# A change to a kernel

A Trainium2 kernel in Tile. Each change is traced through the code before it is run; then its result is given, and at the end why.

## The inputs

From the reference program:

~~~python
D_MODEL = 1024
BATCH = 1
SEQ = 1024
DEPTH = 2
MIX_WIDTH = D_MODEL
GM_GROUPS = 4
GM_CH = MIX_WIDTH // 2 // GM_GROUPS
GM_CHUNK = 128
GM_WIDTH = GM_GROUPS * GM_CH
ATT_HEADS = 8
ATT_HD = MIX_WIDTH // 2 // ATT_HEADS
ATT_WIDTH = ATT_HEADS * ATT_HD
DILATED_PATTERNS = ((128, 1), (512, 4), (2048, 16))
ATT_BLOCK = 128
DIL_PAD = ATT_BLOCK * 16
IN_EVEN = 2 * GM_WIDTH + 3 * ATT_WIDTH + MIX_WIDTH
RW_HEAD = 64
RW_HEADS = D_MODEL // RW_HEAD
RW_DECAY_LORA = 64
RW_AAA_LORA = 64
RMS_EPS = 1e-6
LNX_EPS = 64e-5
N_EVEN = (DEPTH + 1) // 2
N_ODD = DEPTH // 2
kernel_name = "hybrid_gmlp_dilated_alibi_rwkv7"
_first_inputs = setup_inputs
~~~

The reference program's inputs, by name, type and shape:

~~~text
x: float32 [1, 1024, 1024]
ln_even: float32 [1, 1024]
w_in_even: float32 [1, 1024, 3584]
gm_norm: float32 [1, 4, 128]
gm_ws: float32 [1, 4, 128, 128]
gm_b: float32 [1, 4, 128]
w_out_even: float32 [1, 1024, 1024]
ln_odd: float32 [1, 1024]
rw_mu: float32 [1, 6, 1024]
rw_wr: float32 [1, 1024, 1024]
rw_wk: float32 [1, 1024, 1024]
rw_wv: float32 [1, 1024, 1024]
rw_wg: float32 [1, 1024, 1024]
rw_w0: float32 [1, 1024]
rw_w1: float32 [1, 1024, 64]
rw_w2: float32 [1, 64, 1024]
rw_a0: float32 [1, 1024]
rw_a1: float32 [1, 1024, 64]
rw_a2: float32 [1, 64, 1024]
rw_kk: float32 [1, 1024]
rw_ka: float32 [1, 1024]
rw_rk: float32 [1, 16, 64]
rw_lnw: float32 [1, 1024]
rw_lnb: float32 [1, 1024]
rw_wo: float32 [1, 1024, 1024]
final_norm: float32 [1024]
~~~

## The kernel

This version passes the check below. Parts that the changes do not touch are left out, as marked.

~~~python
import math
from contextlib import ExitStack
import concourse.bass as bass
import concourse.tile as tile
from concourse import mybir
from concourse._compat import with_exitstack
F32 = mybir.dt.float32
F32R = mybir.dt.float32r
I32 = mybir.dt.int32
AF = mybir.ActivationFunctionType
OP = mybir.AluOpType
AX = mybir.AxisListType
S = 1024
D = 1024
P = 128
KT = D // P
NB = S // P
CB = 256
GW = 512
HD = 64
NHD = 16
NC = 16
CH = 64
EPS = 1e-6
BIG = 1e30
C0 = math.exp(-0.5)
MAN = {mybir.EngineType.PE, mybir.EngineType.DVE, mybir.EngineType.Activation}
ENG = {mybir.EngineType.PE, mybir.EngineType.DVE, mybir.EngineType.Activation, mybir.EngineType.Pool}
N4 = 34
LQ = 3
SQ = 5
GELU0 = math.sqrt(2.0 / math.pi)
GELU1 = 0.044715 * GELU0
NY = 4
NA = 6
NT = 4
XD = 6
GR = 9
FT = ((("BK", 3), ("BK", 3), ("BK", 3)), (("Nt", 1), ("tm", 1), ("FX", 1)), (("UV", 3), ("UV", 3), ("UV", 3)))
N2 = 7
EVEN_PLAN = (
# ... lines 42 to 60 stand in the diff
        yield name, int(tok[len(name):])
def bc(ap, n, p=P):
    return bass.AP(tensor=ap.tensor, offset=ap.offset, ap=[[0, p], [1, n]])
class Ctx:
    def s4(self, shape, dtype, name):
        return self.p4.tile(shape, dtype, name=name, tag="s4", bufs=N4)
    def s2(self, shape, dtype, name):
        return self.p2.tile(shape, dtype, name=name, tag="s2", bufs=N2)
    def bA(self, shape, name):
        return self.ps.tile(shape, F32, name=name, tag="bA", bufs=3)
    def bB(self, shape, name):
        return self.ps.tile(shape, F32, name=name, tag="bB", bufs=1)
    def bC(self, shape, name):
        return self.ps.tile(shape, F32, name=name, tag="bC", bufs=2)
    def bD(self, shape, name):
        return self.ps.tile(shape, F32, name=name, tag="bD", bufs=1)
def split(g, raw, shape, name, sub):
    nc = g.nc
    hi, lo = g.s4(shape, F32R, name + "h"), g.s4(shape, F32R, name + "l")
    nc.scalar.activation(hi, raw, AF.Copy)
    sub.tensor_tensor(lo, raw, hi.bitcast(F32), OP.subtract)
    return hi, lo
def load_half(g, w, c0, i):
    raw = g.s4([P, 4, CB], F32, "wraw")
    g.nc.sync.dma_start(raw, w[i * 512:(i + 1) * 512, c0:c0 + CB].rearrange("(k p) c -> p k c", p=P))
    return raw
def split_wk(g, raws, sub=None):
    return [split(g, raw, [P, 4, CB], "w", sub or (g.nc.vector if i else g.nc.gpsimd)) for i, raw in enumerate(raws)]
def wk(t):
    return (lambda k: t[k // 4][0][:, k % 4, :]), (lambda k: t[k // 4][1][:, k % 4, :])
def load_wk(g, w, c0, sub=None):
    return wk(split_wk(g, [load_half(g, w, c0, i) for i in range(2)], sub))
def load_m(g, w, c0, i):
    raw = g.s4([P, KT, P], F32, "wraw")
    g.nc.sync.dma_start(raw, w[:, c0 + i * P:c0 + (i + 1) * P].rearrange("(k p) c -> p k c", p=P))
    return raw
def split_wm(g, raws, sub=None):
    return [split(g, raw, [P, KT, P], "w", sub or (g.nc.vector if i else g.nc.gpsimd)) for i, raw in enumerate(raws)]
def wm(t):
    return (lambda k, m: t[m][0][:, k, :]), (lambda k, m: t[m][1][:, k, :])
def load_wm(g, w, c0):
    return wm(split_wm(g, [load_m(g, w, c0, i) for i in range(2)]))
def mm3(nc, ps, ah, al, bh, bl):
    n = 0
    for k in range(KT):
        for a, b in ((ah, bh), (ah, bl), (al, bh)):
            nc.tensor.matmul(ps, a(k), b(k), start=(n == 0), stop=(n == 3 * KT - 1))
            n += 1
def token_major(g, x, w, evac, fs=(0, 1)):
    tokens_major(g, x, ((w, evac),), fs)
def tokens_major(g, x, parts, fs=(0, 1), ahead=lambda b, i: None):
    ps = [None] * len(parts)
    for b in range(4 * fs[0], 4 * fs[-1] + 4):
        sl = slice((b % 4) * P, (b % 4 + 1) * P)
        for i, ((wh, wl), evac) in enumerate(parts):
            if b % 2 == 0:
                ps[i] = g.bA([P, 2, CB], "pj")
            ahead(b, i)
            mm3(g.nc, ps[i][:, b % 2, :], lambda k: x[0][k // 2, b // 4][:, k % 2, sl],
                lambda k: x[1][k // 2, b // 4][:, k % 2, sl], wh, wl)
            if b % 2:
                evac(b // 2, ps[i])
def chan_major(g, x, w, evac, fs=(0, 1)):
    wh, wl = w
    for f in fs:
        for m in range(2):
            ps = g.bA([P, 512], "pj")
            mm3(g.nc, ps, lambda k: wh(k, m), lambda k: wl(k, m),
                lambda k: x[0][k // 2, f][:, k % 2, 0:512], lambda k: x[1][k // 2, f][:, k % 2, 0:512])
            evac(m, f, ps)
def rstd(g, ss, scale, eps, n):
    nc = g.nc
    v = g.sm.tile([P, n], F32, name=f"rv{n}")
    nc.vector.tensor_scalar(v, ss, scale, eps, op0=OP.mult, op1=OP.add)
    s = g.sm.tile([P, n], F32, name=f"rs{n}")
    nc.scalar.activation(s, v, AF.Sqrt)
    r = g.sm.tile([P, n], F32, name=f"rr{n}")
    nc.vector.reciprocal(r, s)
    t = g.sm.tile([P, n], F32, name=f"rt{n}")
    nc.vector.tensor_tensor(t, r, r, OP.mult)
# ... lines 141 to 161 left out
def even_layer(g, a):
# ... lines 163 to 179 left out
    def scale(b, n=1):
        for i in range(n):
            sl = slice(i * D // n, (i + 1) * D // n)
            nc.vector.scalar_tensor_tensor(xt[b][:, sl], xt[b][:, sl], rs[b], lnb[:, sl], op0=OP.mult, op1=OP.mult)
    def transposed(b, qs=(0, 1)):
        sl = slice((b % 4) * P, (b % 4 + 1) * P)
# ... lines 186 to 194 left out
    def ev_v(c):
        def f(b2, ps):
# ... lines 197 to 202 left out
            for i in range(2):
                nc.sync.dma_start(g.dv_d[2 * c + i][:, 2 * b2:2 * b2 + 2],
                                  vt[:, :, 2 * i:2 * i + 2].bitcast(F32).rearrange("p j h e d -> p j h (e d)"))
        return f
    def ev_qk(c, dram, scale):
        def fn(m, f, ps):
# ... lines 209 to 212 left out
            sl = slice(f * 512, (f + 1) * 512)
# ... lines 214 to 217 left out
    def ev_va(c):
        st["va"] = [g.s4([P, 4, CB], F32, "va") for _ in range(2)]
        def fn(b2, ps):
            v = st["va"][b2 // 2][:, 2 * (b2 % 2):2 * (b2 % 2) + 2, :]
# ... lines 222 to 287 left out
    plan = list(order(EVEN_PLAN))
# ... lines 289 to 312 left out
    with g.tc.manual_schedule(engines=MAN):
# ... lines 314 to 316 left out
        for q in range(2):
            t += split_wk(g, wr[0][q:q + 1], nc.vector)
            if q:
                st1 = stat(1)
            transposed(0, (q,))
        w0.append((wk(t), ev_v(0)))
        st1()
# ... lines 324 to 342 left out
    for kind, c in plan:
# ... lines 344 to 355 left out
        for p in list(obs):
# ... lines 357 to 359 left out
def gmlp_consts(g, a):
# ... lines 361 to 367 left out
    for gi in range(4):
        nc.gpsimd.affine_select(ws[:, gi, :], ws[:, gi, :], pattern=[[-1, P]], compare_op=OP.is_ge,
                                fill=0.0, base=0, channel_multiplier=1)
# ... lines 371 to 376 left out
def bias_tiles(g):
    nc, tc = g.nc, g.tc
    with tc.tile_pool(name="bias", bufs=1, reuse_waits="tile") as bp:
        di = bp.tile([P, S], I32, name="di")
        nc.gpsimd.iota(di, pattern=[[-1, S]], base=896, channel_multiplier=1)
# ... lines 382 to 398 left out
        ve.tensor_scalar(t, dist, 0.0, None, op0=OP.is_ge)
# ... lines 400 to 409 left out
class Attention:
# ... lines 411 to 416 left out
    def head(self, h):
# ... lines 418 to 421 left out
        rh, rl = slice(r0, r0 + HD), slice(HD - r0, P - r0)
# ... lines 423 to 488 left out
        for f in range(2):
# ... lines 490 to 493 left out
            sl = slice(f * 512, (f + 1) * 512)
            nc.vector.tensor_tensor(ob[:, sl], ob[:, sl], rb.rearrange("p j t -> p (j t)"), OP.mult)
        return ob
def even_out(g, a, hT):
# ... lines 498 to 500 left out
    with tc.tile_pool(name="e3", bufs=2, reuse_waits="tile") as pool:
# ... lines 502 to 506 left out
        for b in range(NB):
# ... lines 508 to 515 left out
            for c2 in range(2):
# ... lines 517 to 520 left out
                cs = slice(c2 * 512, (c2 + 1) * 512)
# ... lines 522 to 535 left out
def odd_params(g, a):
# ... lines 537 to 560 left out
    g.smask = g.s2([P, 8, CH], F32, "smask")
# ... lines 562 to 573 left out
def lora(g, hT, wt, TH, UA):
    nc = g.nc
    for f in range(2):
# ... lines 577 to 589 left out
        sl = slice(f * 512, (f + 1) * 512)
# ... lines 591 to 626 left out
class Prep:
# ... lines 628 to 646 left out
    def __call__(self, p, f, pk):
        g, nc, pool = self.g, self.g.nc, self.pool
        sl = slice(f * 512, (f + 1) * 512)
        kk, rk = g.pr[:, 8, p:p + 1], g.pr[:, 10, p:p + 1]
        c3 = lambda t: t.rearrange("p (c t) -> p c t", t=CH)
# ... lines 652 to 669 left out
        nc.gpsimd.tensor_copy(g.EC[:, p, f * 8:(f + 1) * 8, None], E3[:, :, CH - 1:CH])
        AR = pool.tile([P, 8, 2, CH], F32, name="AR", bufs=2)
        BK = pool.tile([P, 8, 2, CH], F32, name="BK", bufs=2)
        nc.vector.scalar_tensor_tensor(AR[:, :, 0, 1:CH], c3(ks)[:, :, 1:CH], kk, E3[:, :, 0:CH - 1],
# ... lines 674 to 695 left out
def odd_layer(g, a, hT, wt, out):
# ... lines 697 to 708 left out
    def ev_v(c):
        def fn(b2, ps):
            t = g.s2([P, 2, 2, CB // 2], F32, "rt")
            for j in range(2):
                nc.scalar.activation(t[:, j].rearrange("p e (q d) -> p e q d", d=CH),
                                     ps[:, j].rearrange("p (q e d) -> p e q d", e=2, d=CH), AF.Copy)
                nc.sync.dma_start(g.v_d[(2 * b2 + j) * P:(2 * b2 + j + 1) * P, :, c * P:(c + 1) * P], t[:, j])
# ... lines 716 to 797 left out
        g.nc.scalar.dma_start(g.sg_d[n % KT, :, f * 512:(f + 1) * 512], t)
    def pieces(self):
        for n in range(2 * KT):
            ps = self.g.bA([P, 512], "pj")
            for k in range(KT):
                self.mm(n, ps, k)
                if k == KT - 1:
                    self.finish(n, ps)
                yield
def norms(g):
    nc = g.nc
    g.rn = rn = g.consts.tile([P, NB, 32], F32, name="rn")
    for c2 in range(2):
        for e in range(2):
            for b in range(2):
                l0 = ((2 * e + b) * 2 + c2) * 8
                src = bass.AP(tensor=g.ss_d.tensor, offset=g.ss_d.offset + e * KT * S + c2 * 64 + 32 * b,
                              ap=[[S, 8], [128, NB], [1, 32]])
                nc.sync.dma_start(rn[l0:l0 + 8], src)
    nc.vector.tensor_scalar(rn[0:64], rn[0:64], 1e-24, None, op0=OP.max)
    nc.vector.reciprocal(rn[0:64], rn[0:64])
    nc.vector.tensor_copy(rn[64:128], rn[0:64])
class Rwkv:
    def __init__(self, g, pool):
        nc = g.nc
        self.g, self.pool = g, pool
        self.T = {}
        self.rings = {}
        X = self.ring("X", 0, 1, [P, 2, KT, CH])
        for e in range(2):
            nc.gpsimd.memset(X[32 + 64 * e:64 + 64 * e, :, :, 0:32], 0.0)
        self.Ws = pool.tile([P, KT, CH], F32, name="Ws")
    def ring(self, name, c, n, shape):
        k = name, c % n
        if k not in self.rings:
            self.rings[k] = self.g.s4(shape, F32, name)
        return self.rings[k]
    def load(self, c):
        g, nc = self.g, self.g.nc
        A = self.ring("A", c, NA, [P, KT, 2, CH])
        nc.sync.dma_start(A, g.A_d[:, c])
        BK = self.pool.tile([P, KT, 2, CH], F32, name="BK", bufs=3)
        nc.sync.dma_start(BK, g.BK_d[:, c])
        self.T[c] = dict(A=A, BK=BK)
    def load_uv(self, c):
        g, nc, pool = self.g, self.g.nc, self.pool
        UV = pool.tile([P, 2, KT, CH], F32, name="UV", bufs=3)
        v = g.v_d[c * CH:(c + 1) * CH]
        for e in range(2):
            r = 64 - 64 * e
            nc.sync.dma_start(UV[r:r + 64, e].rearrange("t q d -> t (q d)"), v[:, e])
        self.T[c]["UV"] = UV
    def scores(self, c, qq):
        g, nc, t = self.g, self.g.nc, self.T[c]
        A, BK = t["A"], t["BK"]
        if qq == 0:
            t["MY"] = self.ring("MY", c, NY, [P, NHD, CH])
        pm = self.pm[:, :, qq]
        for i in range(4):
            q = 4 * qq + i
            for j in range(2):
                for e in range(2):
                    r, o = slice(64 * e, 64 * e + 64), slice(64 * (e ^ j), 64 * (e ^ j) + 64)
                    nc.tensor.matmul(pm[o, e, i], BK[r, q, e ^ j], A[r, q, 1], start=True, stop=True)
        nc.scalar.activation(t["MY"].rearrange("p (e q) t -> p e q t", e=2)[:, :, 4 * qq:4 * qq + 4], pm, AF.Copy)
    def alphas(self, c):
        g, nc, t = self.g, self.g.nc, self.T[c]
        M = self.ring("M", c // 2, 2, [P, 2, KT, CH])
        t["AK"] = AK = self.ring("AK", c // 2, 3, [P, 2, KT, CH])[:, c % 2]
        pa, pk = g.bC([P, KT, CH], "pt"), g.bC([P, KT, CH], "pt")
        for q in range(KT):
            for e in range(2):
                r = slice(64 * e, 64 * e + 64)
                nc.tensor.matmul(pa[r, q], t["A"][r, q, 0], t["BK"][r, q, e], start=True, stop=True)
            for e in range(2):
                r, o = slice(64 * e, 64 * e + 64), slice(64 - 64 * e, 128 - 64 * e)
                nc.tensor.matmul(pk[o, q], t["BK"][r, q, 1 - e], t["A"][r, q, 0], start=True, stop=True)
        nc.scalar.activation(M[:, c % 2], pa, AF.Copy)
        nc.scalar.activation(AK, pk, AF.Copy)
    def store_M(self, b2):
# ... lines 878 to 884 stand in the diff
        if c < NC - 1:
            v = BK.rearrange("p q j t -> p q (j t)")
            g.nc.gpsimd.tensor_tensor(v, v, g.EC[:, :, c:c + 1].to_broadcast([P, KT, P]), OP.mult)
    def transposed(self, c):
        g, nc = self.g, self.g.nc
        if c < NC - 1:
            BK = self.T[c]["BK"]
            self.T[c]["BKT"] = BKT = self.ring("BKT", c, NT, [P, KT, P])
            for q in range(2):
                pt = g.bC([P, 4, P], "pt")
# ... lines 895 to 907 stand in the diff
        g, nc, pool = self.g, self.g.nc, self.pool
        Nf = pool.tile([P, 1056], F32, name="Nt", bufs=1)
        Nt = Nf[:, 0:1024].rearrange("p (t s) -> p t s", s=32)
        m = g.MA_d[b2]
        for par in range(2):
            nc.sync.dma_start(Nf[64 * par:64 * par + 64, 0:1024], m.rearrange("k c q t s -> (k c q) (t s)"))
        self.T[2 * b2]["Nt"] = Nf, Nt
    def inverse_p(self, b2):
        g, nc, pool = self.g, self.g.nc, self.pool
        Xf = pool.tile([P, 544], F32, name="xm", bufs=1)
        nc.gpsimd.memset(Xf, 0.0)
        DN = pool.tile([P, 2, 4, 8, 8], F32, name="DN", bufs=1)
        D, Nd = DN[:, 0], DN[:, 1]
        nc.gpsimd.memset(D, 0.0)
        nc.gpsimd.tensor_copy(D.rearrange("p k c t -> p k (c t)")[:, :, 0:64:9],
                              g.rn[:, b2].rearrange("p (k t) -> p k t", t=8))
        self.blank = Xf, D, Nd
    def inverse_a(self, b2):
        g, nc, pool = self.g, self.g.nc, self.pool
        Nf, Nt = self.T[2 * b2]["Nt"]
        Xf, D, Nd = self.blank
        X = Xf[:, 0:512].rearrange("p (c t) -> p c t", t=32)
        r = g.rn[:, b2].rearrange("p (k t) -> p k t", t=8)
        nc.vector.tensor_tensor(Nd, Nf.rearrange("p (k z) -> p k z", z=264)[:, :, 0:256]
                                .rearrange("p k (t s) -> p k t s", s=32)[:, :, :, 0:8],
                                r[:, :, :, None].to_broadcast([P, 4, 8, 8]), OP.mult)
        self.T[2 * b2]["inv"] = Nt, X, D, Nd, Xf
        self.diag(D, Nd, 1, 5)
    def diag(self, D, Nd, t0, t1):
        nc = self.g.nc
        for t in range(t0, t1):
            tv = self.tmp()[:, :4 * t * t].rearrange("p (k c s) -> p k c s", k=4, c=t)
            nc.vector.tensor_tensor(tv, D[:, :, 0:t, 0:t], Nd[:, :, t, 0:t][:, :, None, :].to_broadcast([P, 4, t, t]),
                                    OP.mult)
            nc.vector.tensor_reduce(D[:, :, 0:t, t], tv, AX.X, OP.add)
    def inverse_d(self, b2):
        nc = self.g.nc
        Nt, X, D, Nd, Xf = self.T[2 * b2]["inv"]
        self.diag(D, Nd, 5, 8)
        Xd = Xf.rearrange("p (k z) -> p k z", z=136)[:, :, 0:128].rearrange("p k (c t) -> p k c t", t=32)
        for par in range(2):
            h = slice(64 * par, 64 * par + 64)
            nc.vector.tensor_copy(Xd[h, :, :, 0:8], D[h, :, par:8:2])
        nc.vector.tensor_copy(Nd, D.rearrange("p k c t -> p k t c"))
        self.rows = (s for i in range(1, 4) for s in self.inverse_b(b2, i))
    def inverse_b(self, b2, i):
        g, nc = self.g, self.g.nc
        Nt, X, _, D = self.T[2 * b2]["inv"][:4]
        n, k = 4 * i, 8 * i
        R = g.sm.tile([P, 12, 8], F32, name="R", bufs=1)
        step = 1024 // (n * k)
        for r0 in range(0, 8, step):
            r1 = min(8, r0 + step)
            sh = [P, r1 - r0, n, k]
            tv = self.tmp()[:, :(r1 - r0) * n * k].rearrange("p (r c s) -> p r c s", c=n, s=k)
            nc.vector.tensor_tensor(tv, Nt[:, k + r0:k + r1, 0:k][:, :, None].to_broadcast(sh),
                                    X[:, 0:n, 0:k][:, None].to_broadcast(sh), OP.mult)
            nc.vector.tensor_reduce(R.rearrange("p c r -> p r c")[:, r0:r1, 0:n], tv, AX.X, OP.add)
            yield
        tv = self.tmp()[:, :8 * n * 8].rearrange("p (c t s) -> p c t s", t=8, s=8)
        nc.vector.tensor_tensor(tv, D[:, i][:, None].to_broadcast([P, n, 8, 8]),
                                R[:, 0:n][:, :, None].to_broadcast([P, n, 8, 8]), OP.mult)
        nc.vector.tensor_reduce(X[:, 0:n, k:k + 8], tv, AX.X, OP.add)
        yield
    def inverse_c(self, b2):
        X, xd = self.T[2 * b2]["inv"][1], self.g.XT_d[b2]
        for par in range(2):
            self.g.nc.sync.dma_start(xd[:, :, :, :, par].rearrange("k c q a t -> (k c q) a t"),
                                     X[64 * par:64 * par + 64])
    def load_X(self, b2):
        X, xd = self.ring("X", b2, 1, None), self.g.XT_d[b2]
        for k in range(4):
            b = k % 2
            self.g.nc.sync.dma_start(X[32 * k:32 * k + 32, :, :, 32 * b:32 * b + 32].rearrange("p c q t -> p (c q) t"),
                                     xd[k].rearrange("c q a e t -> (a e) (c q) t"))
    def merge_x(self, b2):
        nc, X = self.g.nc, self.ring("X", b2, 1, None)
        self.T[2 * b2]["mg"] = mg = self.pool.tile([P, 2, KT, 32], F32, name="rt", bufs=2)
        nc.vector.transpose(mg.rearrange("p c q t -> p (c q) t"), X.rearrange("p c q t -> p (c q) t")[:, :, 0:32])
    def merge_a(self, b2):
        g, nc = self.g, self.g.nc
        X, M = self.ring("X", b2, 1, None), self.ring("M", b2, 2, None)
        pt = g.bC([P, 2, KT, 32], "pt")
        self.T[2 * b2]["mh"] = mh = self.pool.tile([P, 2, KT, 32], F32, name="rt", bufs=2)
        for c in range(2):
            for q in range(KT):
                for e in range(2):
                    r, o = slice(64 * e + 32, 64 * e + 64), slice(64 * e, 64 * e + 32)
                    nc.tensor.matmul(pt[o, c, q], M[r, c, q, 0:32], X[r, c, q, 32:64], start=True, stop=True)
        for e in range(2):
            o = slice(64 * e, 64 * e + 32)
            nc.scalar.activation(mh[o], pt[o], AF.Copy)
    def merge_b(self, b2):
        g, nc = self.g, self.g.nc
        X, mg, mh = self.ring("X", b2, 1, None), self.T[2 * b2]["mg"], self.T[2 * b2]["mh"]
        pt = g.bC([P, 2, KT, 32], "pt")
        for c in range(2):
            for q in range(KT):
                for e in range(2):
                    o = slice(64 * e, 64 * e + 32)
                    nc.tensor.matmul(pt[o, c, q], mg[o, c, q], mh[o, c, q], start=True, stop=True)
        for e in range(2):
            o = slice(64 * e, 64 * e + 32)
            nc.scalar.activation(X[o, :, :, 32:64], pt[o], AF.Copy)
    def Wkeys(self, c):
        g, nc, t = self.g, self.g.nc, self.T[c]
        self.pw = pw = g.bA([P, KT, CH], "ch")
        for q in range(KT):
            for e in range(2):
                o, r = slice(64 * e, 64 * e + 64), slice(64 - 64 * e, 128 - 64 * e)
                nc.tensor.matmul(pw[o, q], t["AK"][r, q], t["UV"][r, e, q], start=q == 0, stop=False)
            yield
    def W(self, c):
        g, nc, t = self.g, self.g.nc, self.T[c]
        rest = self.Ystate(c - 1) if c else iter(())
        for q in range(KT):
            for e in range(2):
                o = slice(64 * e, 64 * e + 64)
                nc.tensor.matmul(self.pw[o, q], t["A"][o, q, 0], t["S"][o, q],
                                 start=False, stop=q == KT - 1)
            next(rest, None)
        nc.scalar.activation(self.Ws, self.pw, AF.Copy)
        next(rest, None)
    def U(self, c):
        g, nc, t = self.g, self.g.nc, self.T[c]
        X = self.ring("X", c // 2, 1, None)
        pu = g.bA([P, KT, CH], "ch")
        rest = self.Wkeys(c + 1) if c < NC - 1 else iter(())
        for q in range(KT):
            for e in range(2):
                o = slice(64 * e, 64 * e + 64)
                nc.tensor.matmul(pu[o, q], X[o, c % 2, q], self.Ws[o, q], start=True, stop=True)
            next(rest, None)
        for e in range(2):
            o = slice(64 * e, 64 * e + 64)
            nc.scalar.activation(t["UV"][o, e], pu[o], AF.Copy)
    def new_S(self, c):
        S = self.pool.tile([P, KT, CH], F32, name="S", bufs=3)
        self.T[c]["S"] = S
        return S
    def keep(self, c):
        g = self.g
        if c < NC - 1:
            S = self.new_S(c + 1)
            g.nc.gpsimd.tensor_tensor(S, self.T[c]["S"], g.EC[:, :, c:c + 1].to_broadcast([P, KT, CH]), OP.mult)
    def state(self, c):
        g, nc, t = self.g, self.g.nc, self.T[c]
        if c < NC - 1:
            pd = g.bA([P, KT, CH], "ch")
            for q in range(KT):
                for e in range(2):
                    r = slice(64 * e, 64 * e + 64)
                    nc.tensor.matmul(pd[r, q], t["BKT"][:, q, r], t["UV"][:, e, q], start=True, stop=True)
            S = self.T[c + 1]["S"]
            nc.vector.tensor_tensor(S, pd, S, OP.add)
    def Yout(self, c):
        g, nc, t = self.g, self.g.nc, self.T[c]
        self.py = g.bD([P, KT, CH], "py")
        for q in range(KT):
            for e in range(2):
                nc.tensor.matmul(self.py[64 - 64 * e:128 - 64 * e, q], t["MY"][:, 8 * e + q], t["UV"][:, e, q],
                                 start=q == 0, stop=False)
    def Ystate(self, c):
        g, nc, t = self.g, self.g.nc, self.T[c]
        py, Y = self.py, self.Y
        for q in range(KT):
            for e in range(2):
                r, o = slice(64 * e, 64 * e + 64), slice(64 - 64 * e, 128 - 64 * e)
                nc.tensor.matmul(py[o, q], t["A"][r, q, 1], t["S"][r, q], start=False, stop=q == KT - 1)
            if q < KT - 1:
                yield
        yield
# ... lines 1080 to 1086 stand in the diff
        def zs(i):
            nc.gpsimd.memset(self.new_S(0), 0.0)
        self.pm = g.bB([P, 2, 2, 4, CH], "pm")
        ops = dict(L=gate.load, wx=gate.split, xl=gate.load_x, ld=self.load,
                   g=lambda i: [next(gate.rest, None) for _ in range(i)],
# ... lines 1092 to 1098 stand in the diff
    def ops(self, b, gate):
        c = 2 * b
        return dict(
            U=lambda i: self.U(c + i), st=lambda i: self.state(c + i), keep=lambda i: self.keep(c + i),
            W=lambda i: self.W(c + i), sc=lambda i: self.scores(c + 4 + i // 2, i % 2),
            al=lambda i: self.alphas(c + 4 + i), sM=lambda i: self.store_M(b + 2 + i),
            lM=lambda i: self.load_M(b + 2 + i), ip=lambda i: self.inverse_p(b + 2 + i),
            ia=lambda i: self.inverse_a(b + 2 + i),
            ie=lambda i: self.inverse_d(b + 2 + i), ib=lambda i: [next(self.rows, None) for _ in range(i)],
            ic=lambda i: self.inverse_c(b + 1 + i), lX=lambda i: self.load_X(b + 1 + i),
# ... lines 1109 to 1115 stand in the diff
            gx=lambda i: b + KT + i < 2 * KT and gate.split(b + KT + i),
            Yd=lambda i: self.store_Y(b + i))
    def new_Y(self):
        self.Y = self.pool.tile([P, 2, KT, CH], F32, name="Y", bufs=1)
    def step(self, b, gate):
        self.new_Y()
        ops = self.ops(b, gate)
        for name, i in order(SCAN_STEP):
            ops[name](i)
    def end(self, gate, o):
        g = self.g
        ops = self.ops(NB - 2, gate)
        def store_Y(i):
            self.store_Y(NB - 2 + i)
            if i == 0:
                self.new_Y()
        self.new_Y()
        ops.update(Yd=store_Y, S=lambda i: o.setup_norm() if i else o.setup(), Sb=lambda i: o.bonus(), Lr=o.load, Ls=o.split, Fl=o.operands, Fm=o.centre, Fv=o.variance, Fy=o.scaled,
                   Ft=o.gated, Fs=o.parts, Pl=o.residual, p=o.project, Pn=o.norm, Po=o.store)
        for name, i in order(SCAN_END):
            ops[name](i)
class Out:
    def __init__(self, g, a, out, pool):
        self.g, self.a, self.out, self.pool = g, a, out, pool
        self.raw, self.w, self.T = {}, {}, {}
        self.rest = self.pieces()
    def setup(self):
        g, a, nc = self.g, self.a, self.g.nc
        self.lnw = g.s4([P, D], F32, "lnw")
        nc.sync.dma_start(self.lnw, bc(a["rw_lnw"], D))
        self.bor = g.s4([NHD, S], F32, "bor")
        nc.sync.dma_start(self.bor, g.bo_d.rearrange("e q s -> (e q) s"))
    def setup_norm(self):
        g = self.g
        self.fn = g.s4([P, D], F32, "fn")
        fn = self.a["final_norm"]
        g.nc.sync.dma_start(self.fn, bass.AP(tensor=fn.tensor, offset=fn.offset, ap=[[0, P], [1, D]]))
        self.junk = g.s4([P, D], F32, "junk")
    def bonus(self):
        g, nc = self.g, self.g.nc
        self.bon = g.sm.tile([P, NB, NHD], F32, name="bon", bufs=1)
        pt = g.bC([P, NB, NHD], "pt")
        for b in range(NB):
            nc.tensor.transpose(pt[:, b], self.bor[:, b * P:(b + 1) * P], g.ident[0:NHD, 0:NHD])
        nc.scalar.activation(self.bon, pt, AF.Copy)
    def load(self, j):
        g, c, i = self.g, j // 2, j % 2
        self.raw[j] = raw = g.s4([P, 4, CB], F32, "wraw")
        src = self.a["rw_wo"][0][i * 512:(i + 1) * 512, c * CB:(c + 1) * CB]
        g.nc.sync.dma_start(raw, src.rearrange("(k p) c -> p k c", p=P))
    def split(self, j):
        nc = self.g.nc
        self.w[j] = split(self.g, self.raw.pop(j), [P, 4, CB], "w", nc.vector if j % 3 == 0 else nc.gpsimd)
    def operands(self, b):
        g, nc = self.g, self.g.nc
        t = self.T.setdefault(b, {})
        Y, vt, t["sq"] = [self.pool.tile([P, 1056 if k == "Nt" else 1024], F32, name=k, bufs=n)[:, 0:1024]
                          .rearrange("p (h d) -> p h d", d=CH) for k, n in FT[b % len(FT)]]
        nc.sync.dma_start(Y, g.Y_d[b])
        nc.sync.dma_start(vt.rearrange("p h d -> p (h d)"), g.v_d[b * P:(b + 1) * P].rearrange("t e c -> t (e c)"))
        sg = g.s4([P, KT, P], F32, "sg")
        nc.sync.dma_start(sg, g.sg_d[:, :, b * P:(b + 1) * P].rearrange("q p t -> p q t"))
        t.update(Y=Y, v=vt, sg=sg)
    def centre(self, b):
        g, nc, t = self.g, self.g.nc, self.T[b]
        Y = t["Y"]
        mu = g.sm.tile([P, NHD], F32, name="gmu")
        nc.vector.tensor_reduce(mu, Y, AX.X, OP.add)
        nc.vector.tensor_scalar(mu, mu, 1.0 / CH, None, op0=OP.mult)
        nc.gpsimd.tensor_tensor(Y, Y, mu[:, :, None].to_broadcast([P, NHD, CH]), OP.subtract)
        nc.scalar.activation(t["sq"], Y, AF.Square)
    def variance(self, b):
        g, nc, t = self.g, self.g.nc, self.T[b]
        var = g.sm.tile([P, NHD], F32, name="gvar")
        nc.vector.tensor_reduce(var, t["sq"], AX.X, OP.add)
        t["rs"] = rstd(g, var, 1.0 / CH, 64e-5, NHD)
        vt = t["v"]
        nc.gpsimd.tensor_tensor(vt, vt, self.bon[:, b][:, :, None].to_broadcast([P, NHD, CH]), OP.mult)
    def scaled(self, b):
        nc, t = self.g.nc, self.T[b]
        Y = t["Y"]
        nc.vector.tensor_tensor(Y, Y, t["rs"][:, :, None].to_broadcast([P, NHD, CH]), OP.mult)
        Yv = Y.rearrange("p (e q) d -> p e q d", e=2)
        nc.gpsimd.tensor_tensor(Yv, Yv, self.lnw.rearrange("p (q e d) -> p e q d", e=2, d=CH), OP.mult)
        y2 = t["sq"].rearrange("p (q e) d -> p q e d", e=2)
        nc.gpsimd.tensor_tensor(y2.rearrange("p q e d -> p e q d"), Yv, t["v"].rearrange("p (e q) d -> p e q d", e=2), OP.add)
    def gated(self, b):
        g, nc, t = self.g, self.g.nc, self.T[b]
# ... lines 1204 to 1212 left out
    def parts(self, b):
        t = self.T[b]
        t["yh"], t["yl"] = split(self.g, t["sg"], [P, KT, P], "y", self.g.nc.gpsimd)
    def residual(self, b):
        self.T.setdefault(b, {})["x1"] = x1 = self.g.s4([P, D], F32, "x1")
        self.g.nc.sync.dma_start(x1, self.g.x1_d[b])
    def pieces(self):
        g, nc = self.g, self.g.nc
        for b in range(NB):
            t = self.T.setdefault(b, {})
# ... lines 1223 to 1237 left out
    def norm(self, b):
        g, nc = self.g, self.g.nc
        x1 = self.T[b]["x1"]
# ... lines 1241 to 1244 left out
    def store(self, b):
        self.g.nc.sync.dma_start(self.out[0, b * P:(b + 1) * P, :], self.T[b]["x1"])
@with_exitstack
def build(ctx, tc, a, out):
# ... lines 1249 to 1254 left out
    g.sm = ctx.enter_context(tc.tile_pool(name="small", bufs=2))
    g.p4 = pool(name="p4")
    g.p2s = ctx.enter_context(ExitStack())
    g.p2 = g.p2s.enter_context(tc.tile_pool(bufs=1, name="p2", side="right"))
# ... lines 1259 to 1261 left out
    nc.gpsimd.iota(jp, pattern=[[1, P]], base=0, channel_multiplier=-1)
# ... lines 1263 to 1273 left out
    g.A_d = dram.tile([P, NC, KT, 2, CH], F32, name="A_d")
    g.BK_d = dram.tile([P, NC, KT, 2, CH], F32, name="BK_d")
# ... lines 1276 to 1279 left out
    g.MA_d = [dram.tile([4, 2, KT, 32, 32], F32, name=f"MA_{b}") for b in range(NB)]
    g.XT_d = [dram.tile([4, 2, KT, 16, 2, 32], F32, name=f"XT_{b}") for b in range(NB)]
    g.Y_d = [dram.tile([P, NHD, CH], F32, name=f"Y_{b}") for b in range(NB)]
# ... lines 1283 to 1303 left out
~~~

## The check

Each version is built for the chip and then run in the instruction-level simulator with its race detector on. The run must end, and the outputs must be finite and agree with the reference within bounds. A version can fail by a data race, a semaphore race, a deadlock, NaN or inf, wrong values, a read of memory that it has not written, or a refusal by the build. The simulator fills memory that was never written with NaN and refuses most reads of bytes that still belong to an earlier tile. Tile gives a tile its slot at its first write; tiles of one tag take their slots in the order in which the code first writes them, while other ready work may be reordered; a deadlock over slots is found when the kernel is built.

## Change 1, to the kernel above

~~~diff
--- before.py
+++ after.py
@@ -42,19 +42,19 @@
     "q0 k0 h0 z2 h1 q1 h2 k1 h3 va0 s0 h4 u0 h5 z3 h6 z0 h7 va1 s1 u1 z1")
 SCAN_START = (
     "g4 L2 g4 L4 L3 g7 al0 al1 sM0 ip0 wx2 g2 sc0 L7 g2 sc1 dec0 L9 uv0 ld2 g3 wx3 sc2 g2 wx4 sc3 dec1 g2 lM0 T0 "
-    "ld3 L6 g4 msk0 ia0 L5 g2 al2 wx5 g2 sc4 T1 ld4 g3 al3 sM1 ie0 sc5 dec2 g3 wx6 ib8 sc6 g2 sc7 dec3 uv1 T2 zs0 "
-    "g3 ic0 g4 wx7 msk1 ip1 lM1 lX0 keep0 g4 T3 g5 L8 mx0 xl0 V0 ma0 g2 wx8 xl1 ia1 msk2 g2 xl2 mb0 ie1 W0 ld5 "
-    "msk3 g2 xl3 ib3")
+    "ld3 L6 g4 mA0 mY0 ia0 L5 g2 al2 wx5 g2 sc4 T1 ld4 g3 al3 sM1 ie0 sc5 dec2 g3 wx6 ib8 sc6 g2 sc7 dec3 uv1 T2 "
+    "zs0 g3 ic0 g4 wx7 mA1 mY1 ip1 lM1 lX0 keep0 g4 T3 g5 L8 mx0 xl0 V0 uv2 ma0 g2 wx8 xl1 ia1 mA2 g2 xl2 mb0 ie1 "
+    "W0 ld5 mA3 g2 xl3 ib3")
 SCAN_STEP = (
-    "U0 al0 ib2 st0 al1 sM0 uv0 Y0 keep1 ib1 W1 sc0 ib1 U1 uv1 ld6 st1 sc1 ib1 ic0 dec0 Y1 lM0 W2 keep2 ip0 lX0 "
-    "gx1 sc2 Yd0 T0 msk0 g2 ia0 sc3 g2 mx0 ma0 ie0 g2 dec1 T1 mb0 msk1 g3 ib3 ld7 gl2")
+    "U0 al0 ib2 st0 al1 Y0 uv1 keep1 mA0 mA1 W1 sM0 sc0 ib3 ld6 U1 sc1 g1 mY0 mY1 ic0 st1 dec0 lM0 Y1 g1 W2 keep2 "
+    "ip0 lX0 gx1 uv2 sc2 Yd0 T0 g1 sc3 ia0 ld7 mx0 ma0 dec1 ie0 g2 mb0 g2 T1 g2 ib3 gl2")
 SCAN_END = (
-    "Lr1 S0 Fl0 uv0 U0 g1 Fm0 ib2 Lr5 Lr2 st0 Y0 keep1 g1 ib1 W1 Lr6 uv1 ib1 Lr7 Ls5 U1 ib1 ic0 Ls2 gx1 lX0 Ls7 "
-    "st1 Sb0 Y1 Ls1 Ls6 Fv0 W2 keep2 Fl1 mx0 g4 ma0 g2 mb0 Yd0 Lr0 g2 Pl1 U2 Fm1 Fy0 st2 Fv1 Lr4 Lr3 Fy1 Y2 W3 "
-    "Ls0 Ft0 Ls3 U3 Fs0 Y3 R3 Ft1 Pl0 Ls4 Fl2 Fl3 Fm2 Pl7 Fm3 Fv2 Pl3 Fs1 p5 p3 Fy2 Fv3 p4 Fy3 p2 p5 p27 Fl4 S1 "
-    "Ft2 Pl4 p2 Pl2 Fl5 Fs2 Pl6 p6 Fm4 Yd1 p5 Fm5 Fv4 Fy4 Ft3 p11 p16 Fs3 Fv5 Fy5 p3 p2 Pn1 Ft4 Pn0 Fs4 p4 p21 "
-    "Fl7 Fl6 Fm6 Fm7 Pl5 Fv6 Ft5 p12 p2 Fs5 Fy6 Fv7 p30 Fy7 Po1 Pn2 Pn4 p13 Po2 Ft6 Fs6 Pn3 p14 Ft7 Po0 Po4 p13 "
-    "Fs7 p3 p27 Pn5 Pn6 p26 Po6 Po5 Pn7 Po3 Po7")
+    "Lr1 S0 Fl0 U0 ib2 g1 Fm0 Lr5 Lr2 st0 Y0 keep1 mY0 mY1 g1 W1 ib3 Lr6 uv1 Lr7 Ls5 U1 ic0 Ls2 gx1 lX0 Ls7 st1 "
+    "Sb0 Y1 Ls1 Ls6 Fv0 W2 keep2 Fl1 mx0 g4 ma0 g2 mb0 Yd0 Lr0 g2 Pl1 U2 Fm1 Fy0 st2 Fv1 Lr4 Lr3 Fy1 Y2 W3 Ls0 "
+    "Ft0 Ls3 U3 Fs0 Y3 R3 Ft1 Pl0 Ls4 Fl2 Fl3 Fm2 Pl7 Fm3 Fv2 Pl3 Fs1 p5 p3 Fy2 Fv3 p4 Fy3 p2 p5 p27 Fl4 S1 Ft2 "
+    "Pl4 p2 Pl2 Fl5 Fs2 Pl6 p6 Fm4 Yd1 p5 Fm5 Fv4 Fy4 Ft3 p11 p16 Fs3 Fv5 Fy5 p3 p2 Pn1 Ft4 Pn0 Fs4 p4 p21 Fl7 "
+    "Fl6 Fm6 Fm7 Pl5 Fv6 Ft5 p12 p2 Fs5 Fy6 Fv7 p30 Fy7 Po1 Pn2 Pn4 p13 Po2 Ft6 Fs6 Pn3 p14 Ft7 Po0 Po4 p13 Fs7 "
+    "p3 p27 Pn5 Pn6 p26 Po6 Po5 Pn7 Po3 Po7")
 def order(text):
     for tok in text.split():
         name = tok.rstrip("0123456789")
@@ -878,7 +878,7 @@
         M = self.ring("M", b2, 2, None)
         for k in range(4):
             b = k % 2
-            self.g.nc.scalar.dma_start(self.g.MA_d[b2][k].rearrange("c q t s -> t (c q) s"),
+            self.g.nc.sync.dma_start(self.g.MA_d[b2][k].rearrange("c q t s -> t (c q) s"),
                                      M[32 * k:32 * k + 32, :, :, 32 * b:32 * b + 32].rearrange("p c q s -> p (c q) s"))
     def decayed(self, c):
         g, BK = self.g, self.T[c]["BK"]
@@ -895,13 +895,16 @@
                 for i in range(4):
                     nc.tensor.transpose(pt[:, i, :], BK[:, 4 * q + i].rearrange("p j t -> p (j t)"), g.ident)
                 nc.scalar.activation(BKT[:, 4 * q:4 * q + 4], pt, AF.Copy)
-    def masks(self, c):
+    def mask_AK(self, c):
+        nc, t = self.g.nc, self.T[c]
+        for r in (slice(0, 64), slice(64, 128)):
+            nc.gpsimd.affine_select(t["AK"][r], t["AK"][r], pattern=[[0, KT], [1, CH]], compare_op=OP.is_ge, fill=0.0,
+                                    base=-1, channel_multiplier=-1)
+    def mask_MY(self, c):
         nc, t = self.g.nc, self.T[c]
         for r in (slice(0, 64), slice(64, 128)):
             nc.gpsimd.affine_select(t["MY"][r], t["MY"][r], pattern=[[0, NHD], [1, CH]], compare_op=OP.is_ge, fill=0.0,
                                     base=0, channel_multiplier=-1)
-            nc.gpsimd.affine_select(t["AK"][r], t["AK"][r], pattern=[[0, KT], [1, CH]], compare_op=OP.is_ge, fill=0.0,
-                                    base=-1, channel_multiplier=-1)
     def tmp(self):
         return self.pool.tile([P, 1024], F32, name="tm", bufs=1)
     def load_M(self, b2):
@@ -1080,7 +1083,7 @@
         nc.scalar.activation(Y[:, c % 2], py, AF.Copy)
     def store_Y(self, b):
         for e in range(2):
-            self.g.nc.scalar.dma_start(self.g.Y_d[b].rearrange("(c t) h d -> t c h d", c=2)[:, :, 8 * e:8 * e + 8],
+            self.g.nc.sync.dma_start(self.g.Y_d[b].rearrange("(c t) h d -> t c h d", c=2)[:, :, 8 * e:8 * e + 8],
                                      self.Y[64 - 64 * e:128 - 64 * e])
     def start(self, gate):
         g, nc = self.g, self.g.nc
@@ -1092,7 +1095,7 @@
                    sc=lambda i: self.scores(i // 2, i % 2), al=self.alphas, sM=self.store_M, lM=self.load_M,
                    ip=self.inverse_p, ia=self.inverse_a, ie=self.inverse_d, ib=lambda i: [next(self.rows, None) for _ in range(i)],
                    ic=self.inverse_c, lX=self.load_X, mx=self.merge_x, ma=self.merge_a, mb=self.merge_b,
-                   dec=self.decayed, T=self.transposed, msk=self.masks,
+                   dec=self.decayed, T=self.transposed, mA=self.mask_AK, mY=self.mask_MY,
                    uv=self.load_uv, V=lambda i: list(self.Wkeys(i)), W=self.W, keep=self.keep, zs=zs)
         for name, i in order(SCAN_START):
             ops[name](i)
@@ -1109,7 +1112,7 @@
             mx=lambda i: self.merge_x(b + 1 + i), ma=lambda i: self.merge_a(b + 1 + i),
             mb=lambda i: self.merge_b(b + 1 + i), dec=lambda i: self.decayed(c + 4 + i),
             T=lambda i: self.transposed(c + 4 + i), Y=lambda i: self.Yout(c + i),
-            msk=lambda i: self.masks(c + 4 + i), R=lambda i: list(self.Ystate(c + i)),
+            mA=lambda i: self.mask_AK(c + 4 + i), mY=lambda i: self.mask_MY(c + 2 + i), R=lambda i: list(self.Ystate(c + i)),
             uv=lambda i: self.load_uv(c + 2 + i), ld=lambda i: c + i < NC and self.load(c + i),
             g=lambda i: [next(gate.rest, None) for _ in range(i)],
             gl=lambda i: b + KT + i < 2 * KT and gate.load(b + KT + i),
~~~

### Trace

1. Hunks, in order.
 - Plan strings: `msk` becomes `mA`/`mY`. START gains `uv2`. STEP and END reorder `Y0`, `uv`, `sM0`, `ib`, `ld`, `g` and `dec`. END drops `uv0` and adds `mY0 mY1`. Touched: tags UV, BK and S, rings AK, MY and A, PSUM tags bA and bD.
 - `store_M`: scalar queue to sync queue; ring M, DRAM `MA_d`.
 - `masks` is split into `mask_AK` and `mask_MY`.
 - `store_Y`: scalar queue to sync queue; tile Y, DRAM `Y_d`.
 - `start` ops: `mA`, `mY` replace `msk`.
 - `ops`: `mA` uses `c + 4 + i`, `mY` uses `c + 2 + i`.

2. Names. `order` strips the trailing digits, so `mA0` gives ("mA", 0). Both dictionaries define `mA` and `mY`, and END takes its dictionary from `self.ops(NB - 2, gate)`. No `msk` token remains in the three strings. No dangling name.

3. UV coverage. `load_uv` is direct in START: chunks 0, 1, 2. In STEP it is `c + 2 + i`, so `uv1`, `uv2` load c+3, c+4. END runs at b=6, c=12, and handles U0 to U3 as chunks 12 to 15, so the steps take b=0..5. Step 0 loads 3, 4; step 3 (c=6) loads 9, 10; step 5 (c=10) loads 13, 14; END `uv1` loads 15. Each chunk is loaded once. `T[c+4]` exists by then: START ends with `ld5`, and each step loads c+6 and c+7.

4. UV slots, `bufs=3`. Does UV[c+3] displace a tile still needed? It follows UV[c], whose users are `Wkeys(c)`, `U(c)`, `state(c)` and `Yout(c)`. STEP reads `U0 al0 ib2 st0 al1 Y0 uv1`, so all precede it. UV[c+4] displaces UV[c+1]; `U1`, `st1`, `Y1` all precede `uv2`. In END, `st0 Y0` precede `uv1`, which takes chunk 12's slot. `Fl2` later takes three UV slots after `Y3`. No slot cycle.
 First reads: `U(c)` runs `Wkeys(c + 1)`. In step 0, U0 needs UV1 and U1 needs UV2, which is the new START load. In step 1, U0 needs UV3 and U1 needs UV4, both from step 0. In END, U2 needs UV15, loaded before it.

5. AK masking. `alphas(c+4+i)` writes AK; `mA0 mA1` follow `al0 al1` in STEP. In START, `mA0` to `mA3` follow `al0` to `al3`, and `V0`, the first AK read, comes after `mA0`. Step b masks chunks 2b+4 and 2b+5; `Wkeys(2b+4)` runs in U1 of step b+1. The ring has three pairs: pair b+2 replaces pair b-1, last read by `Wkeys(2b-1)` in U0 of step b-1. Closed by those indices.

6. MY masking is the new delay. START scores chunks 0 to 3 (`sc0`..`sc7`) but masks only 0 and 1, after `sc1` and `sc3` respectively. Who masks 2 and 3? Step 0 `mY0 mY1` with `c + 2 + i` gives 2 and 3, and the reader `Yout(2)` is step 1's `Y0`. Step 5 masks 12 and 13 and scores 14 and 15. END's `mY0 mY1` mask 14 and 15, ahead of `Y2` and `Y3`.
 Ring `NY = 4`: `scores(c+4)` overwrites MY[c], and `Y0` precedes `sc0`. `scores(c+5)` overwrites MY[c+1], and `Y1` precedes `sc2`. The masked slots (c+2)%4 and (c+3)%4 are not those being rewritten. Every chunk is masked exactly once before it is read.

7. py and Y. `W(c+1)` starts `Ystate(c)`, which takes `self.py` at its first `next`. STEP has `Y0 .. W1 .. Y1 g1 W2`, so the accumulation opened by `Yout` is closed before the next `Yout` takes the single bD slot. `Yd0` follows W2, when both halves of Y are written. END preserves this with `Y0 W1 Y1 W2 Yd0 Y2 W3 Y3 R3 Yd1`.

8. A and BK loads. `ld6` overwrites A[c], last read by `Ystate(c)` inside W1; `W1 .. ld6` holds. `ld7` overwrites A[c+1], read by `Ystate(c+1)` inside W2; `W2 .. ld7` holds. `ld7` moved earlier: BK has 3 buffers, so BK[c+7] needs BK[c+4], whose last reader is `T0`; `T0 g1 sc3 ia0 ld7` puts it first. `dec0` (in place on BK) follows `sc1` and precedes `T0`; `dec1` follows `sc3` and precedes `T1`. BKT (`NT = 4`): `T0` comes after `st0`, `T1` after `st1`.

9. S, 3 buffers. `keep1` allocates S[c+2] with S[c] and S[c+1] live: three. `keep2` comes after W1, which ended S[c]. `st0` precedes `keep1`, and `st1` precedes `keep2` and W2, so sums are complete.

10. Inversion. `inverse_b` yields 2 for i=1 (step 32), 2 for i=2 (step 8), and 3+1 for i=3 (step 3): 8 in all. A step does 2+3 for the old generator and 3 at the end for the new one: 8. END does 2+3. `ic0` follows `ib3` in both. `lM0` (Nt, one buffer) follows `ib3`; `ip0` (xm, DN) follows `ic0`. `lX0` follows U1, the last reader of the old X. `ia0` precedes `ie0`; `mx0 ma0` precede `mb0`.

11. Gate. STEP had 2+2+2+3=9 pieces and now has 1+1+1+2+2+2=9. Two now run before `gx1`: can they need an unsplit weight? START totals 64 pieces, eight full values of n, with `wx8` already done. Step b starts at 64+9b and `gx1` splits n=b+9, first used at 72+8b, local index 8-b. For b=0 that is 8 and for b=5 it is 3, so the two early pieces (0, 1) never reach it. END's index is 2, with two pieces before `gx1`.
 bA has 3 slots: an open gate tile, `pw`, and one of `pu`/`pd`. In U the old `pw` has been consumed by W. The count never passes three.

12. DMA queues. The Trainium skill (DMA page) states that same-queue placement does not order dependent DMAs; completion semaphores do. `lM0` reads `MA_d[b2]` written by `sM0`, and `Fl` reads `Y_d`; both are DRAM pool tiles, declared by `dram.tile`, whose dependencies Tile tracks and waits on. `sM0` still precedes `lM0` and follows both alphas. M slot b%2 is overwritten by pair b+2 after `merge_a(b)` of the previous step. Could a blocked sync queue close a cycle? For its data, each sync DMA waits only on work earlier in the plan, so likely no. SBUF-to-DRAM on SP is an HWDGE copy without cast or accumulate, hence legal. `affine_select` is unchanged in operands, on SBUF.

13. Weighing. No step leaves a fault. The riskiest new access is `Yout` on MY masked a step later, closed by `mY=lambda i: self.mask_MY(c + 2 + i)` with START's `mY0`, `mY1` and END's `mY0 mY1`. Next is the UV rotation, closed by `Y0 uv1` and `Y1 .. uv2`. Residual doubt lies with the omitted lines of `odd_layer` and the gate. The forecast is a pass.

Verdict before the run: it passes the check (chance of passing: 90 in 100).

### Result

The version passed the check. It also gave the right result on a Trainium2 chip.

## Why change 1 passed

A near version produced NaN or inf:

~~~text
NonfiniteError: XT_7_144 has 16384 nan elements, 100%
~~~

From that version to this one:

~~~diff
--- before.py
+++ after.py
@@ -50,5 +50,5 @@
     "ip0 lX0 gx1 uv2 sc2 Yd0 T0 g1 sc3 ia0 ld7 mx0 ma0 dec1 ie0 g2 mb0 g2 T1 g2 ib3 gl2")
 SCAN_END = (
-    "Lr1 S0 Fl0 U0 ib2 g1 Fm0 Lr5 Lr2 st0 Y0 keep1 mY0 mY1 g1 W1 ib3 Lr6 uv1 Lr7 Ls5 U1 Ls2 gx1 lX0 Ls7 ic0 st1 "
+    "Lr1 S0 Fl0 U0 ib2 g1 Fm0 Lr5 Lr2 st0 Y0 keep1 mY0 mY1 g1 W1 ib3 Lr6 uv1 Lr7 Ls5 U1 ic0 Ls2 gx1 lX0 Ls7 st1 "
     "Sb0 Y1 Ls1 Ls6 Fv0 W2 keep2 Fl1 mx0 g4 ma0 g2 mb0 Yd0 Lr0 g2 Pl1 U2 Fm1 Fy0 st2 Fv1 Lr4 Lr3 Fy1 Y2 W3 Ls0 "
     "Ft0 Ls3 U3 Fs0 Y3 R3 Ft1 Pl0 Ls4 Fl2 Fl3 Fm2 Pl7 Fm3 Fv2 Pl3 Fs1 p5 p3 Fy2 Fv3 p4 Fy3 p2 p5 p27 Fl4 S1 Ft2 "
~~~

The order is easiest to break where the inverse crosses DRAM. `inverse_c` stores each inverse into `self.g.XT_d[b2]`, and `load_X` reads it back. In SCAN_END both tokens use `b + 1 + i` with b = 6, so both handle `XT_d[7]`. The passing string has `U1 ic0 Ls2 gx1 lX0`, which puts the store first. `ib3` stands before `ic0`: `ib2` and `ib3` finish the 8 yields of `inverse_b`, 3 having run in the last step.

The near version had `U1 Ls2 gx1 lX0 Ls7 ic0`, so the load was issued before any write of that tile. Its message names `XT_7` and 16384 NaN elements. One `xd[k]` holds 2 x 8 x 16 x 2 x 32 = 16384 elements, the read of one of the four DMAs in `load_X`. This fits the check's NaN fill of unwritten memory.

Tile follows dependencies in the order in which the code writes them, so a store placed after the load cannot feed it. Moving only `ic0` cured it.

The other moves hold as well: `mY` masks chunks c+2 and c+3 before `Yout`, and `uv1` and `uv2` follow the last readers of the UV slots they take.

The trace in hindsight. The forecast was right. Steps 4 to 8 close the new UV, MY, A and BK accesses. The decisive pair was not checked outright: step 10 says `ic0` follows `ib3` and `lX0` follows U1, but never that `ic0` precedes `lX0`, and step 12 follows `MA_d` and `Y_d`, not `XT_d`.

Step 3 is false twice. "START ends with `ld5`": it ends `ld5 mA3 g2 xl3 ib3`. "each step loads c+6 and c+7": in step 5, c = 10, `c + i < NC` is false for 16 and 17, so nothing is loaded; step 4 already loaded 14 and 15.

Steps 3 and 11 rest on six steps b = 0 to 5, and step 11 also on the gate's `mm` and `split`; the loop that calls `step` and those two methods are left out. The pass settles step 13's doubt about them for this version.

To carry over. When a schedule string is reordered, check every DRAM round trip in each of its strings, here among others `ic` before `lX` and `sM` before `lM` with the same index, besides slot rotation and mask order.
